# A change to a kernel

A Trainium2 kernel in raw Bass for eight cores. Each change is traced through the code before it is run; then its result is given, and at the end why.

## The inputs

From the reference program:

~~~python
D_MODEL = 1024
BATCH = 8
SEQ = 2048
DEPTH = 1
D_MIX = D_MODEL
CONV_DIM = D_MIX // 2
CONV_KSIZE = 3
SB_HEADS = 8
SB_HEAD_DIM = 64
SB_DIM = SB_HEADS * SB_HEAD_DIM
Q_BLOCK = 128
D_FF = 4 * D_MODEL
N_MOD = 6
EPS = 1e-6
IN_SPLITS = (CONV_DIM, 2 * CONV_DIM, 3 * CONV_DIM,
             3 * CONV_DIM + SB_DIM, 3 * CONV_DIM + 2 * SB_DIM)
D_IN = 3 * CONV_DIM + 3 * SB_DIM
def setup_inputs(seed: int = 0) -> dict:
    key = jax.random.key(seed)
    ks = jax.random.split(key, 20)
    f32 = jnp.float32
    nrm = lambda k, shape, s: jax.random.normal(k, shape, f32) * s
    return {
        "x": nrm(ks[0], (BATCH, SEQ, D_MODEL), 1.0),
        "c": nrm(ks[1], (BATCH, D_MODEL), 1.0),
        "w_ada": nrm(ks[2], (D_MODEL, N_MOD * D_MODEL), D_MODEL ** -0.5),
        "b_ada": nrm(ks[3], (N_MOD * D_MODEL,), 0.01),
        "norm1_g": 1.0 + nrm(ks[4], (D_MODEL,), 0.02),
        "w_in": nrm(ks[5], (D_MODEL, D_IN), D_MODEL ** -0.5),
        "conv_w": nrm(ks[6], (CONV_KSIZE, CONV_DIM), CONV_KSIZE ** -0.5),
        "q_norm_g": 1.0 + nrm(ks[7], (SB_HEAD_DIM,), 0.02),
        "k_norm_g": 1.0 + nrm(ks[8], (SB_HEAD_DIM,), 0.02),
        "conv_out_g": 1.0 + nrm(ks[9], (CONV_DIM,), 0.02),
        "attn_out_g": 1.0 + nrm(ks[10], (SB_DIM,), 0.02),
        "w_out": nrm(ks[11], (D_MIX, D_MODEL), D_MIX ** -0.5),
        "norm2_g": 1.0 + nrm(ks[12], (D_MODEL,), 0.02),
        "w_ff1": nrm(ks[13], (D_MODEL, D_FF), D_MODEL ** -0.5),
        "w_ff2": nrm(ks[14], (D_FF, D_MODEL), D_FF ** -0.5),
    }
~~~

## The kernel

This version passes the check below. Parts that the changes do not touch are left out, as marked.

~~~python
import numpy as np
import ml_dtypes
import concourse.bass as bass
import concourse.mybir as mybir
from contextlib import ExitStack
from concourse.bass_utils import run_bass_kernel_spmd
F32 = mybir.dt.float32
BF16 = mybir.dt.bfloat16
AF = mybir.ActivationFunctionType
ALU = mybir.AluOpType
S = 2048
D = 1024
DIN = 3072
DFF = 4096
EPS = 1e-6
KB = 1024
NV = 96
V_C, V_BADA, V_G1, V_G2, V_CONV, V_GQ, V_GK, V_GMIX = 0, 8, 56, 64, 72, 84, 85, 86
C_ID, C_TRI, C_COMP, C_BLK, C_ONES, C_NEGM = 0, 128, 256, 384, 512, 640
SM_MODT = 0
SM_A1, SM_S1, SM_A2, SM_S2 = 48, 56, 64, 72
SM_SC32 = 80
SM_SS1, SM_RS1, SM_SS2, SM_RS2 = 88, 104, 120, 136
SM_SSM, SM_RSM = 152, 184
SM_HALO = 216
SM_C64, SM_EPS = 250, 251
NTT = 4
UNITS = []
for _i in range(NTT):
    for _c in range(4):
        for _kb in range(4 * _i + 3, -1, -1):
            UNITS.append((_i, _c, _kb))
NU = len(UNITS)
COMPS = [sum(1 for u in UNITS[:n] if u[2] > 0) for n in range(NU + 1)]
LASTU = [n for n, u in enumerate(UNITS) if u[2] == 0]
def qlo_of(n):
    i, c, kb = UNITS[n]
    return max(0, kb - 4 * i) * 128
FSTEPS = [(0, 0), (1, 0), (2, 0), (3, 0)] + [(q, t) for q in (3, 0, 1, 2) for t in (1, 2, 3)]
HALVES = ("Q", "V", "C", "F1", "F2")
ADA_HEAD = (0, 1, 2, 3)
ADA_MID = (6, 7, 8, 9, 4, 5, 10, 11)
GATE = (4, 5, 10, 11)
def on_act(task):
    k = task[0]
    if k == "T":
        return task[1] == 0 and task[2] % 2 == 0
    if k == "N":
        return task[1] > 0 and task[2] % 2 == 0
    if k == "F1":
        return task[1] >= 4
    return False
def apart(task):
    return task[0] == "Q" and task[1] == 0 and task[2] < 4
def group(task):
    return task[:-1] if task[0] in HALVES else task
def filler():
    conv = lambda t: [("C", t, j, p, h) for j in range(4) for p in range(3) for h in range(2)]
    norm = lambda t: [("T", t, kc) for kc in range(8)]
    qk = lambda t, m: [("Q", t, m, 0), ("Q", t, m, 1), ("Q", t, 4 + m, 0), ("Q", t, 4 + m, 1)]
    val = lambda t, m: [("V", t, m, 0), ("V", t, m, 1)]
    out = lambda t: [("O", t, tbi, fh, p) for tbi in range(4) for fh in range(2) for p in range(2)]
    norm2 = lambda t: [("N", t, kc) for kc in range(8)]
    f1 = lambda s: [("F1", s, ffc, h) for ffc in range(8) for h in range(2)]
    f2 = lambda s: [("F2", s, tbi, fh, h) for tbi in range(4) for fh in range(2) for h in range(2)]
    def weave(a, b, n):
        return [x for i in range(max(len(a), len(b)) // n + 1) for x in a[i * n:i * n + n] + b[i * n:i * n + n]]
    q = [("A", ci) for ci in ADA_HEAD] + norm(0)
    q += [("Q", 0, m, h) for h in range(2) for m in range(4)] + [("Q", 0, m, h) for m in range(4, 8) for h in range(2)]
    for m in (3, 2, 1, 0):
        q += val(0, m)
    q += norm(1)
    qkv = lambda t: [x for m in range(4) for x in qk(t, m) + val(t, m)]
    q += weave(qkv(1), conv(0)[:12], 6) + conv(0)[12:] + [("A", 6)] + norm(2) + [("A", 7)]
    q += weave(qkv(2), conv(1)[:12], 6) + conv(1)[12:] + [("A", 8), ("A", 9)] + norm(3)
    q += weave(qkv(3), conv(2)[:6], 6) + [("A", 4)] + conv(2)[6:15] + [("A", 5)] + conv(2)[15:] + [("A", 10)] + conv(3)[:CUT] + out(0)[:8] + [("A", 11)] + out(0)[8:] + conv(3)[CUT:] + norm2(0)
    for s in range(4):
        q += f1(s) + f2(s)
    q += out(1) + out(2) + norm2(1) + out(3) + f1(4) + norm2(2) + f2(4) + f1(5) + norm2(3)
    q += f2(5) + f1(6)
    for s in range(7, 16):
        q += f1(s) + f2(s - 1)
    q += f2(15)
    return q
MM = 0.2155
DMA_RATE = 0.33
TAIL = {"PA": 0.163 + 0.152, "PD": 0.163 + 0.106, "PP": 0.0, "AP": 0.1 + 0.144, "AD": 0.1 + 0.102, "AA": 0.1 + 0.2, "DP": 0.085 + 0.146, "DA": 0.085 + 0.146, "DD": 0.085 + 0.105,
        "PM": 0.3, "AM": 0.3, "DM": 0.2, "MP": 0.0, "MA": 0.0, "MD": 0.0, "MM": 0.0}
SWITCH = {("f", "v"): 0.094, ("v", "s"): 0.121, ("s", "f"): 0.104, ("v", "f"): 0.104, ("f", "s"): 0.1, ("s", "v"): 0.1}
def modes(t):
    if t[0] != "PB":
        return "ff"
    n = t[1]
    first = "v" if avs_of(n) else "s"
    if n >= NU:
        return first + "v"
    return first + ("f" if UNITS[n][2] >= 4 * UNITS[n][0] else "s")
def took(e, t):
    k = t[0]
    if e == "P":
        w = lambda u: (512 - qlo_of(u)) / 512 * MM
        if k == "PA":
            n = t[1]
            return 2 * w(n) + (2 * w(n - 1) if n and UNITS[n - 1][2] > 0 else 0)
        if k == "PB":
            n = t[1]
            s = sum(w(u) for u in avs_of(n))
            if n < NU:
                s += w(n) + (SWITCH["v", "s"] if s else 0)
                if UNITS[n][2] >= 4 * UNITS[n][0]:
                    s += 0.11 + SWITCH["s", "f"]
            return s
        if k == "A":
            return 8 * MM if t[1] in GATE else 0.8
        return {"T": 0.23, "N": 0.23, "QB": MM, "SC": 0.12, "SA": 0.12}.get(k, 4 * MM)
    if e == "A":
        if k in ("AU", "AL", "AR"):
            return {"AU": 0.065, "AL": 0.107, "AR": 0.05}[k] + 0.836e-3 * 2 * (512 - qlo_of(t[1]))
        return {"X": 0.97, "XR": 0.49, "T": 0.68, "Q": 0.5, "QB": 1.3, "RS": 0.5, "NS": 0.97, "NR": 0.5, "N": 0.68, "F1": 0.5}[k]
    if k == "VA":
        return 0.058 + 1.055e-3 * 2 * (512 - qlo_of(t[1]))
    if k == "VY":
        return 0.6
    if k == "VS":
        return 0.345
    if k == "C":
        return (0.6, 0.68, 1.2)[t[3]]
    if k == "CT":
        return (0.39, 0.73, 0.66)[t[3]]
    if k == "F1":
        return 0.61 if on_act(t) else 1.41
    if k == "A":
        return 0.61 if t[1] in GATE else (0.5 if t[1] == 3 else 0.09)
    return {"X": 1.14, "XN": 0.665, "T": 0.455, "QB": 0.665, "V": 0.6, "SC": 0.08, "SA": 0.08, "AF": 0.3, "W": 1.2, "O": 0.67, "NS": 1.15, "NN": 0.67,
            "N": 0.455, "F2": 1.41}[k]
PAIR = False
NA = 2
ALIAS = False
def avs_of(n):
    if not PAIR:
        return [n - 3] if 3 <= n < NU + 3 else []
    return [u for u in (n - 4, n - 3) if 0 <= u < NU] if n % 2 == 0 else []
def pb_of(u):
    return next(n for n in range(u + 3, u + 5) if u in avs_of(n))
PB_END = max(pb_of(u) for u in range(NU)) + 1
def held_for(t):
    k = t[0]
    if k == "C" and t[3] == 2:
        return 0.7
    if k in ("F1", "F2"):
        return 0.7
    return None
def evictor(g):
    k = g[0]
    if k == "Q":
        return "D", ("QB",) + g[1:]
    if k == "QB" or on_act(g):
        return "A", g
    return "D", g
HOLD = 0.0
AGE_A, AGE_D, AGE_S = 1.5, 6.0, 6.0
LOOK = 40
CUT = 18
def plan():
    q = filler()
    U = lambda i, c, kb: UNITS.index((i, c, kb))
    ops, first = {}, {}
    def op(e, t, *pre):
        ops[(e, t)] = [x for x in pre if x is not None]
    Q = ("Q", "V", "C")
    qb = [("QB", t[1], t[2]) for t in q if t[0] == "Q" and t[3] == 1]
    sc = [("SC", t[1], t[2]) for t in q if t[0] == "C" and t[3:] == (2, 1)]
    cs = [t[:-1] for t in q if t[0] == "C" and t[-1] == 1]
    f1 = [t[:-1] for t in q if t[0] == "F1" and t[-1] == 1]
    f2 = [t[:-1] for t in q if t[0] == "F2" and t[-1] == 1]
    ada = ADA_HEAD + ADA_MID
    tile_ops = lambda t, kinds: [("P", x) for x in q if x[0] in kinds and x[1] == t and x[-1] == 1]
    for x in q:
        k = x[0]
        if k in HALVES and x[-1] == 1:
            op("P", x, ("P", x[:-1] + (0,)))
        if k == "A":
            ci = x[1]
            op("P", x, ("M", ("ada", ci)), ("M", ("g1b",)) if ci in (4, 5) else ("M", ("g2b",)) if ci in (10, 11) else None)
            op("D", x, ("P", x))
        if k == "T":
            t, kc = x[1:]
            w = tile_ops(t - 2, Q) if t >= 2 else []
            op("P", x, *[("D", ("XN", t, b)) for b in range(4)], *w, ("P", ("A", 3)) if t == 0 and kc >= 6 else None)
            op("A" if on_act(x) else "D", x, ("P", x), *([("D", ("A", c)) for c in ADA_HEAD]))
        hT = lambda t: [("A" if on_act(("T", t, kc)) else "D", ("T", t, kc)) for kc in range(8)]
        if k == "Q":
            t, it, h = x[1:]
            if h == 0:
                op("P", x, ("M", ("win", 3 + it // 4)), *hT(t))
                if t == 0 and it < 4:
                    ops[("P", x)][0] = ("M", ("win", 3, 0))
            else:
                if t == 0 and it < 4:
                    ops[("P", x)].append(("M", ("win", 3)))
                b = ("QB", t, it)
                n = qb.index(b)
                op("A", x[:-1], ("P", x), ("P", qb[n - 2]) if n >= 2 else None)
                op("P", b, ("A", x[:-1]))
                op("A", b, ("P", b), ("D", qb[n - 2]) if n >= 2 else None)
                op("D", b, ("A", b))
        if k == "V":
            if x[-1] == 0:
                op("P", x, ("M", ("win", 5)), *hT(x[1]))
            else:
                op("D", x[:-1], ("P", x))
        if k == "C":
            t, j, p, h = x[1:]
            g = x[:-1]
            if h == 0:
                op("P", x, ("M", ("win", (1, 2, 0)[p])), *hT(t), *([("D", ("XN", 3, b)) for b in range(4)] if t >= 2 else []))
            else:
                c = ("SC", t, j)
                n = sc.index(c)
                last = sc[n - 1][1:] if n else None
                op("D", g, ("P", x), ("D", (("C", t, j, 0) if p == 1 else ("CT", t, j, 2))) if p else None, ("P", sc[n - 1]) if p == 2 and n else None,
                   ("D", ("C",) + last + (2 if ALIAS else 1,)) if p == 0 and n else None, ("D", ("CT",) + last + (2,)) if p == 1 and n else None)
                if p == 1:
                    for k3 in range(3):
                        op("D", ("CT", t, j, k3), ("D", ("CT", t, j, k3 - 1) if k3 else g), ("D", ("C",) + last + (2,)) if n and not k3 else None)
                if p == 2:
                    op("P", c, ("D", g))
                    op("D", c, ("P", c))
        if k == "O":
            t, tbi, fh, p = x[1:]
            op("P", x, *[("D", ("W", kc)) for kc in range(8)], ("D", ("C", t, 3, 2)) if p == 0 else ("D", ("VY", 4 * t + 3)), ("M", ("x1", t)), ("A", ("RS", t)))
            op("D", x, ("P", x))
            if (fh, p) == (1, 1):
                if t == 0:
                    op("D", ("NS", t, tbi), ("D", x), *tile_ops(2, Q), ("P", ("A", 11)))
                else:
                    op("A", ("NS", t, tbi), ("D", x), ("P", ("F1", 3, 7, 1)))
        if k == "N":
            t, kc = x[1:]
            w = tile_ops(3, Q) if t == 0 else []
            op("P", x, *[("D", ("NN", t, b)) for b in range(4)], ("D", ("AF",)), *w)
            op("A" if on_act(x) else "D", x, ("P", x))
        if k == "F1":
            s, ffc, h = x[1:]
            if h == 0:
                qq, t = FSTEPS[s]
                op("P", x, ("M", ("w1", s if s < 4 else -1, qq)), *[("A" if on_act(("N", t, kc)) else "D", ("N", t, kc)) for kc in range(8)], ("D", ("A", 11)), ("P", f1[f1.index(x[:-1]) - 1] + (1,)) if f1.index(x[:-1]) else None)
            else:
                g = x[:-1]
                n = f1.index(g)
                if on_act(g):
                    op("A", g, ("P", x), ("D", f1[n - 2]), ("M", ("out", 0)), ("A", f1[n - 1]) if on_act(f1[n - 1]) else None)
                op("D", g, ("A", g) if on_act(g) else ("P", x), ("P", ("F2", s - 2, 3, 1, 1)) if s >= 2 else None, ("D", f1[n - 1]) if n else None)
        if k == "F2":
            s, tbi, fh, h = x[1:]
            if h == 0:
                op("P", x, ("M", ("w2", s if s < 4 else -1, FSTEPS[s][0])), *[("D", ("F1", s, f)) for f in range(8)])
            else:
                op("D", x[:-1], ("P", x), ("D", ("A", 10)), ("D", ("A", 11)))
    for t in range(4):
        for b in range(4):
            op("D" if t else "A", ("X", t, b), ("M", ("x", t, b)), ("P", ("T", t - 1, 7)) if t else None)
            op("D", ("XN", t, b), ("A", ("XR", t, b // 2)))
        for p in range(2):
            op("A", ("XR", t, p), ("D" if t else "A", ("X", t, 2 * p)), ("D" if t else "A", ("X", t, 2 * p + 1)))
        op("A", ("RS", t), ("D", ("SC", t, 3)), ("D", ("SA", t, 3)))
        op("A", ("NR", t), *[("A" if t else "D", ("NS", t, b)) for b in range(4)])
        for b in range(4):
            op("D", ("NN", t, b), ("A", ("NR", t)), ("P", ("N", t - 1, 7)) if t else None, ("M", ("out", 0)) if t else None)
    op("D", ("AF",), *[("D", ("A", c)) for c in (6, 7, 8, 9)])
    for kc in range(8):
        op("D", ("W", kc), ("M", ("wo", kc)), ("D", ("A", 4)), ("D", ("A", 5)), *tile_ops(3, ("Q",)))
    for n, (i, c, kb) in enumerate(UNITS):
        op("P", ("PA", n), ("A", ("AL", n)), ("A", ("AR", n - 1)) if n else None, ("P", ("PA", n - 1)) if n else None)
        op("P", ("PB", n), ("A", ("AU", n - 1)) if n else None, ("D", ("QB", i, c)), ("D", ("QB", i, 4 + c)), ("P", ("PB", n - 1)) if n else None)
        op("A", ("AU", n), ("P", ("PB", n)), ("D", ("VA", n - 4)) if n >= 4 else None)
        op("A", ("AL", n), ("A", ("AU", n)), ("P", ("PA", n - 2)) if n >= 3 else None)
        op("A", ("AR", n), ("P", ("PA", n)), ("D", ("VA", n - 2)) if n >= 2 else None)
        op("D", ("VA", n), ("A", ("AR", n)), ("P", ("PB", pb_of(n - NA))) if n >= NA else None)
        if kb == 0:
            m = 4 * i + c
            op("D", ("VS", m), ("D", ("VY", m)), ("P", ("SA",) + divmod(m - 1, 4)) if m else None)
            op("D", ("VY", m), ("P", ("PB", pb_of(n))), *([("D", ("XN", 3, b)) for b in range(4)] if i >= 2 else []),
               *([("D", ("XN", 1, b)) for b in range(4)]), ("D", ("W", 7)) if i == 3 else None)
            op("P", ("SA", i, c), ("D", ("VS", m)))
            op("D", ("SA", i, c), ("P", ("SA", i, c)))
    for n in range(NU, PB_END):
        op("P", ("PB", n), ("P", ("PB", n - 1)))
    for n, (i, c, kb) in enumerate(UNITS):
        pb = ops[("P", ("PB", pb_of(n)))]
        pb.append(("D", ("VA", n)))
        if kb == 4 * i + 3 and n:
            pb.append(("D", ("VY", 4 * i + c - 1)))
        if kb >= 4 * i and c == 0:
            pb.append(("D", ("V", i, kb - 4 * i)))
    dma = {"S": [], "G": []}
    def move(queue, name, mb, *pre):
        op("M", name, *pre)
        dma[queue].append((name, mb))
    for b in range(4):
        move("S", ("x", 0, b), 0.5)
    for b, p in ((0, ("XN", 1, 3)), (1, ("XN", 1, 3)), (2, ("XN", 1, 3)), (3, ("XN", 1, 3))):
        move("S", ("x", 2, b), 0.5, ("D", p))
    for b in range(4):
        move("S", ("x", 3, b), 0.5, ("D", ("XN", 2, b)))
    move("S", ("g1b",), 0.5, ("P", ("T", 3, 7)))
    move("S", ("wo", 0), 0.5, ("P", ("T", 3, 7)))
    move("S", ("wo", 1), 0.5, ("D", ("XN", 3, 2)))
    for kc in range(2, 8):
        move("S", ("wo", kc), 0.5, ("D", ("W", kc - 2)))
    move("S", ("g2b",), 0.5, ("D", ("QB", 3, 7)))
    move("S", ("x1", 0), 2.0, ("D", ("W", 7)), *tile_ops(2, Q))
    move("S", ("x1", 1), 2.0, ("P", ("PB", NU - 1)))
    move("S", ("x1", 2), 2.0, ("P", ("PB", PB_END - 1)), ("M", ("w1", 3, 3)))
    move("S", ("x1", 3), 2.0, ("D", ("VA", NU - 1)))
    move("S", ("out", 0), 2.0, ("D", ("F2", 3, 3, 1)))
    for ci in ADA_HEAD:
        move("G", ("ada", ci), 2.0)
    move("G", ("win", 3, 0), 1.0)
    move("G", ("win", 3), 1.0)
    for f in (4, 5):
        move("G", ("win", f), 2.0)
    for b in range(4):
        move("G", ("x", 1, b), 0.5)
    for f in (1, 2, 0):
        move("G", ("win", f), 2.0)
    move("G", ("ada", 6), 2.0)
    for a, b in zip(ADA_MID[1:7], ADA_MID[:6]):
        move("G", ("ada", a), 2.0, ("P", ("A", b)))
    move("G", ("ada", 11), 2.0, ("P", ("A", 10)))
    move("G", ("w1", 0, 0), 4.0, ("P", ("C", 3, 3, 2, 1)))
    move("G", ("w2", 0, 0), 4.0)
    for f in range(1, 4):
        move("G", ("w1", f, f), 4.0, ("P", ("F1", f - 1, 7, 1)))
        move("G", ("w2", f, f), 4.0, ("P", ("F2", f - 1, 3, 1, 1)))
    op("M", ("w1", -1, 3))
    op("M", ("w2", -1, 3))
    move("G", ("w1", -1, 0), 4.0, *[("P", ("O", 3, 3, 1, 1))])
    move("G", ("w2", -1, 0), 4.0)
    for f, s in ((1, 6), (2, 9)):
        move("G", ("w1", -1, f), 4.0, ("P", ("F1", s, 7, 1)))
        move("G", ("w2", -1, f), 4.0, ("P", ("F2", s, 3, 1, 1)))
    after, left = {}, {}
    for o, pre in ops.items():
        left[o] = len(pre)
        for p in pre:
            assert p in ops, (o, p)
            after.setdefault(p, []).append(o)
    fin, ready = {}, {}
    now = {"P": 5.5, "A": 5.0, "D": 7.0, "S": 2.0, "G": 5.5}
    open_ = {"P": [], "A": [], "D": []}
    order = {"P": [], "A": [], "D": []}
    links = 6.0
    rank = {x: n for n, x in enumerate(q)}
    bank_at = {b: 0.0 for b in range(8)}
    lru = {b: -1 for b in range(8)}
    user, bank, free = {}, {}, {}
    group_open = [None]
    mode = ["f"]
    seq = [0]
    def done(o, at):
        fin[o] = at
        for s in after.get(o, []):
            left[s] -= 1
            if left[s] == 0:
                admit(s)
    def admit(o):
        ready[o] = max([fin[p] + TAIL[p[0] + o[0]] for p in ops[o]] + [0.0])
        if o[0] in open_:
            open_[o[0]].append(o)
# ... lines 371 to 377 left out
    def banks():
        if ("P", ("Q", 0, 7, 1)) not in fin:
            return range(8)
        out = [5, 6, 7]
        if ("A", ("AU", NU - 1)) in fin:
            out = [0, 1] + out
        if ("A", ("AR", NU - 1)) in fin:
            out = [2, 3] + out
        if ("D", ("VY", 15)) in fin:
            out = [4] + out
        return sorted(out)
    INF = 1e9
    def pick_pe():
# ... lines 391 to 404 left out
        else:
            fb = sorted(((bank_at[b], lru[b], b) for b in banks()))
            least = min([max(t0, e[0]) for e in fb])
            if least < INF:
# ... lines 409 to 412 left out
                for r, o in pend:
                    if r > head + LOOK:
                        break
                    if o[1][0] in HALVES and o[1][-1] == 1:
# ... lines 417 to 433 left out
    def pick(e):
# ... lines 435 to 442 left out
        def key(o):
            x = o[1]
            if x[0] in att:
                return (ready[o] - (AGE_A if e == "A" else AGE_D), att[x[0]], x[1])
            if x[0] in slow and e == "D":
                return (ready[o] + AGE_S, 9, 0)
            return (ready[o], 5, 0)
        return t, min(can, key=key)
    while True:
        best = None
        p = pick_pe()
# ... lines 454 to 521 left out
ORDER, BANK, FREE = plan()
# ... lines 523 to 549 left out
FILL, AEV, VEV = count()
ARENA = 207104
A_AT = [94, 96, 188][:NA]
EARLY = {group(x) for x in ORDER["P"][:ORDER["P"].index(("PB", 0))] if x[0] != "PA" and BANK[group(x)] < 5}
assert all(BANK[group(x)] > 4 for x in ORDER["P"][ORDER["P"].index(("PB", 0)):ORDER["P"].index(("PB", NU - 1))] if x[0] not in ("PA", "PB"))
def build(nc):
    di = lambda n, s, d: nc.dram_tensor(n, s, d, kind="ExternalInput").ap()
# ... lines 557 to 565 left out
    out_d = nc.dram_tensor("out", [S, D], F32, kind="ExternalOutput").ap()
    es = ExitStack()
    sb = lambda n, s, d: es.enter_context(nc.sbuf_tensor(n, s, d))
    sem = lambda n: es.enter_context(nc.semaphore(n))
    AR = sb("arena", [128, ARENA // 2], BF16)
# ... lines 571 to 575 left out
    PS = [es.enter_context(nc.psum_tensor("ps%d" % i, [128, 1024], F32)) for i in range(4)]
    def bank(b):
        return PS[b // 2][:, (b % 2) * 512:(b % 2) * 512 + 512]
    def bank_bf(b):
        return PS[b // 2][:, (b % 2) * 512:(b % 2) * 512 + 256].bitcast(BF16)
    def pair(k):
        return PS[k][:].rearrange("p (a b) -> p a b", b=512)
    def view(kb, shape, dt):
        off = int(kb * KB)
        n = 1
        for d_ in shape[1:]:
            n *= d_
        a = AR[:, off // 2:(off + n * (4 if dt == F32 else 2)) // 2]
        if dt == F32:
            a = a.bitcast(F32)
        if len(shape) == 3:
            a = a.rearrange("p (a b) -> p a b", b=shape[2])
        return a
    sm = lambda o, n=1: small[:, o:o + n]
    ident = cbf[:, C_ID:C_ID + 128]
    TRI = cbf[:, C_TRI:C_TRI + 128]
    COMP = cbf[:, C_COMP:C_COMP + 128]
    BLK = cbf[:, C_BLK:C_BLK + 128]
    ONES = cbf[:, C_ONES:C_ONES + 128]
    NEGM = cbf[:, C_NEGM:C_NEGM + 128]
# ... lines 601 to 609 left out
    WIN_AT = {3: 106, 4: 114, 5: 122, 1: 130, 2: 138, 0: 146}
# ... lines 611 to 614 left out
    csb = view(186, [128, 512], F32)
    acc = csb if ALIAS else view(188, [128, 512], F32)
    cu = view(190, [128, 2 + 512], F32)
    ysq = view(192.25, [128, 512], BF16)
# ... lines 619 to 622 left out
    XS_AT = [[40, 44, 48, 52], [56, 60, 64, 68], [48, 52, 64, 68], [48, 52, 64, 68]]
# ... lines 624 to 628 left out
    RING_AT = [122, 186, 130, 138, 40, 48, 56, 64]
# ... lines 630 to 639 left out
    ZP, BP, OB = pair(0), pair(1), 4
# ... lines 641 to 651 left out
    p_z, a_u, a_sp, p_b, a_r, p_comp, v_a, p_o, v_ya, v_yasq = [sem(n) for n in (
        "p_z", "a_u", "a_sp", "p_b", "a_r", "p_comp", "v_a", "p_o", "v_ya", "v_yasq")]
# ... lines 654 to 657 left out
    HEAD_V = max(VEV[evictor(g)[1]] for g in EARLY if evictor(g)[0] == "D")
    HEAD_A = max(AEV[evictor(g)[1]] for g in EARLY if evictor(g)[0] == "A")
# ... lines 660 to 663 left out
    def ring_of(s):
        if s < 4:
            return 0, s + 1
        return {3: (0, 4), 0: (4, 1), 1: (0, 5), 2: (4, 2)}[FSTEPS[s][0]]
# ... lines 668 to 712 left out
        def ada_src(ci):
            return wada_d[:, ci * 512:(ci + 1) * 512].rearrange("(kc p) n -> p kc n", p=128)
        def win_load(f):
            pool.dma_start(out=win[f], in_=win_d[:, f * 512:(f + 1) * 512].rearrange("(kc p) n -> p kc n", p=128)).then_inc(ld_win[f], 16)
        def w1_load(q, h, slot):
            pool.dma_start(out=ring[slot], in_=wff1_d[512 * h:512 * h + 512, q * 1024:(q + 1) * 1024].rearrange("(kc p) n -> p kc n", p=128)).then_inc(ld_ring[slot], 16)
        def w2_load(q, h, slot):
            pool.dma_start(out=ring[slot], in_=wff2_d[q * 1024 + 512 * h:q * 1024 + 512 * h + 512, :].rearrange("(kc p) n -> p kc n", p=128)).then_inc(ld_ring[slot], 16)
# ... lines 721 to 762 left out
    def _(pe):
# ... lines 764 to 783 left out
        def h_ready(t):
            pe.wait_ge(v_ev, max(VEV[("T", t, kc)] for kc in range(8) if not on_act(("T", t, kc))))
            if t == 0:
                pe.wait_ge(a_ev, max(AEV[("T", 0, kc)] for kc in range(0, 8, 2)))
        def fill(task):
# ... lines 789 to 814 left out
            if k == "QB":
                t, it = task[1:]
                bank_free(task)
                pe.wait_ge(a_ev, AEV[("Q", t, it)])
                pe.matmul(bank(BANK[task]), lhsT=BLK, rhs=sq[QBS.index(task) % 2], start=True, stop=True).then_inc(p_fill, 1)
            if k == "V":
                t, tbi, h = task[1:]
# ... lines 822 to 844 left out
            if k == "SC":
# ... lines 846 to 848 left out
                for tbi in range(4):
                    last = pe.matmul(bank(BANK[task])[:, tbi:tbi + 1], lhsT=ysq[:, tbi * 128:(tbi + 1) * 128], rhs=ONES[:, 0:1], start=True, stop=True)
                last.then_inc(p_fill, 1)
            if k == "SA":
# ... lines 853 to 855 left out
                for tbi in range(4):
                    last = pe.matmul(bank(BANK[task])[:, tbi:tbi + 1], lhsT=yasq[:, tbi * 128:(tbi + 1) * 128], rhs=ONES[:, 0:1], start=True, stop=True)
                last.then_inc(p_fill, 1)
            if k == "A":
# ... lines 860 to 921 left out
        def remainders(n):
            qlo = qlo_of(n)
            start = UNITS[n][2] == 4 * UNITS[n][0] + 3
            if n and UNITS[n - 1][2] > 0:
                qp = qlo_of(n - 1)
                pe.wait_ge(a_r, n)
                for h in range(2):
                    last = pe.matmul(BP[:, h, qp:512], lhsT=COMP, rhs=sp_v[(n - 1) % 3][:, h, qp:512], start=False, stop=False, skip_group_check=True)
                last.then_inc(p_comp, 1)
            elif n:
                pe.wait_ge(a_r, n)
            pe.wait_ge(a_sp, n + 1)
            for h in range(2):
                last = pe.matmul(BP[:, h, qlo:512], lhsT=TRI, rhs=sp_v[n % 3][:, h, qlo:512], start=start, stop=False, skip_group_check=True)
            last.then_inc(p_b, 1)
        def weighted(n):
# ... lines 938 to 945 left out
            for h in range(2):
                hh = 2 * c + h
                last = pe.matmul(bank(OB)[64 * h:64 * h + 64, qlo:512], lhsT=v_v[:, kb, hh * 64:(hh + 1) * 64], rhs=a_v[n % NA][:, h, qlo:512],
                                 start=start, stop=kb == 0, tile_position=(0, 64 * h), skip_group_check=True)
            last.then_inc(p_o, 1)
        def scores(n):
# ... lines 952 to 961 left out
            for h in range(2):
                last = pe.matmul(ZP[:, h, qlo:512], lhsT=k_v[64 * h:64 * h + 64, c, kb * 128:(kb + 1) * 128], rhs=q_v[i % 2][64 * h:64 * h + 64, c, qlo:512],
                                 start=True, stop=not diag, tile_position=(64 * h, 0), skip_group_check=True)
            if diag:
                for h in range(2):
                    last = pe.matmul(ZP[:, h, qlo:qlo + 128], lhsT=ident, rhs=NEGM, start=False, stop=True, skip_group_check=True)
            last.then_inc(p_z, 1)
        for x in ORDER["P"]:
# ... lines 970 to 1083 left out
    def _(dve):
# ... lines 1085 to 1249 left out
        for x in ORDER["D"]:
            if x[0] == "VA":
                n = x[1]
                qlo = qlo_of(n)
                if n >= NA:
                    dve.wait_ge(p_o, n - NA + 1)
                dve.wait_ge(a_r, n + 1)
                dve.tensor_tensor(out=a_v[n % NA][:, :, qlo:512], in0=u_v[n % 4][:, :, qlo:512], in1=r_v[n % 2][:, :, qlo:512], op=ALU.mult).then_inc(v_a, 1)
            elif x[0] == "VY":
                m = x[1]
# ... lines 1260 to 1279 left out
def prep_inputs(inputs):
# ... lines 1281 to 1304 left out
    for b in range(x.shape[0]):
# ... lines 1306 to 1311 left out
        vecs[:, V_GQ] = np.tile(f(inputs["q_norm_g"]), 2)
        vecs[:, V_GK] = np.tile(f(inputs["k_norm_g"]), 2)
# ... lines 1314 to 1319 left out
_CACHE = {}
def kernel(**inputs):
    in_maps = prep_inputs(inputs)
    if "nc" not in _CACHE:
        nc = bass.Bass("TRN2", target_bir_lowering=False)
        build(nc)
        _CACHE["nc"] = nc
    nc = _CACHE["nc"]
    res = run_bass_kernel_spmd(nc, in_maps, core_ids=list(range(8)))
    out = np.stack([np.asarray(r["out"], dtype=np.float32) for r in res.results], axis=0)
    return out
~~~

## The check

Each version is built for the chip and then run in the instruction-level simulator with its race detector on. The run must end, and the outputs must be finite and agree with the reference within bounds. A version can fail by a data race, a semaphore race, a deadlock, NaN or inf, wrong values, a read of memory that it has not written, or a refusal by the build. The simulator fills memory that was never written with NaN and refuses most reads of bytes that still belong to an earlier tile. The race detector takes semaphore waits and drains, with what follows from them, as order. Queue order serves between TensorE's matmuls and transposes, except in the row-tile case below; on another engine it does not order a compute instruction's write after an earlier compute instruction's read, whatever the distance. It also counts as data races, when nothing orders them, two engines on one PSUM bank and 32-partition quadrant, reads included; two matmuls from different row tiles of one tiling mode into one bank and quadrant; and two Pool instructions in which different Q7 cores both read or both write the same 16 partitions, the cores being counted from each operand's start partition. A wait on an engine's compute instruction covers its earlier compute instructions. Most reads of SBUF or PSUM bytes last written under another tensor's name are refused, padding included.

## Change 1, to the kernel above

~~~diff
--- before.py
+++ after.py
@@ -133,9 +133,9 @@
         return 0.61 if t[1] in GATE else (0.5 if t[1] == 3 else 0.09)
     return {"X": 1.14, "XN": 0.665, "T": 0.455, "QB": 0.665, "V": 0.6, "SC": 0.08, "SA": 0.08, "AF": 0.3, "W": 1.2, "O": 0.67, "NS": 1.15, "NN": 0.67,
             "N": 0.455, "F2": 1.41}[k]
-PAIR = False
-NA = 2
-ALIAS = False
+PAIR = True
+NA = 3
+ALIAS = True
 def avs_of(n):
     if not PAIR:
         return [n - 3] if 3 <= n < NU + 3 else []
~~~

### Trace

1. There is one hunk with three constants.
 - `PAIR = True`: changes `avs_of`, `pb_of`, and so the place of the weighted matmuls (`p_o`, bank 4) in `ORDER["P"]`.
 - `NA = 3`: `A_AT` becomes `[94, 96, 188]`; the `a_v[n % NA]` slots, the `p_o` wait and the VA prerequisite change.
 - `ALIAS = True`: `acc = csb` at 186 KiB instead of its own view at 188, and one DVE prerequisite in `plan` changes.

2. PAIR, by hand. `avs_of(0)` and `avs_of(2)`: the latter tests -2 and -1, so it is empty. `avs_of(4)=[0,1]`, `avs_of(6)=[2,3]`, `avs_of(80)=[76,77]`, `avs_of(162)=[158,159]`. With NU = 4·(4+8+12+16) = 160, every unit 0..159 occurs once, ascending. `PB_END` = 163, as 159+3 gave before. Chain lengths are 4, 8, 12 and 16, all even, so no pair straddles two heads. The bank 4 start is still placed behind the previous VY by `pb.append(("D", ("VY", 4 * i + c - 1)))`.

3. Can pairing with three slots close a cycle? VA(5) needs weighted(2), in PB(6). PB(6) needs AU(5), VA(2) and VA(3). AU(5) needs VA(1). VA(6) needs weighted(3), also in PB(6). Every edge leads to an earlier unit, and `plan` orders by these edges. No cycle follows from the printed edges; `weighted` is partly left out.

4. The a slots. The wait `dve.wait_ge(p_o, n - NA + 1)` at n=3 is `p_o >= 1`, weighted(0), and 3 % 3 = 0 is the slot that unit 0 used. At n=80 it is 78, covering unit 77, slot 2. At n=159 it is 157, covering unit 156, slot 0. The reader uses `a_v[n % NA]` too. Reuse within the slots closes.

5. ALIAS. Does the first tap overwrite `csb` while C p=1 still reads it? `plan` puts CT 0 behind C p=1. The next p=0 goes behind the last p=2 through `2 if ALIAS else 1`. The DVE semaphore waits for these are in left-out lines, so plan order is shown but the waits are not. This remains unconfirmed. The old bytes 188..190 are no longer `acc`.

6. Who else has 188..190 KiB? An a tile is indexed `[:, h, qlo:512]` with two heads, in bf16: 2·512·2 = 2048 bytes, so slot 2 is 188..190. `cu` starts at 190, so conv does not touch it. `RING_AT = [122, 186, 130, 138, ...]` places ring slot 1 at 186. `w1_load` fills a slot from 512 rows by 1024 columns, rearranged to 4×1024 per partition, 8192 bytes in bf16 (the spacing 122, 130, 138 agrees). Ring slot 1 is therefore 186..194 and contains the whole third a tile.

7. Is ring slot 1 filled only after attention ends? `ring_of(s)` for s < 4 gives base 0, so w1 and w2 of the first steps take slots 0..3, slot 1 included. The modelled gate is `move("G", ("w1", 0, 0), 4.0, ("P", ("C", 3, 3, 2, 1)))`: the last conv group only. That frees the conv buffers 186..193.25, which was the full condition while 188 was `acc`. It names no VA and no `p_o`. The later loads of the first steps wait for F1 and F2 of the previous step, again no VA.

8. Does attention still run then? ACT per full-width unit costs about 0.92 + 0.96 + 0.91 = 2.8 µs in `took`, so 160 units, some narrower, take over 400 µs. The Q, V and C fillers are 96 groups of about 1.7 µs, some 165 µs on PE, next to roughly 190 µs of attention matmuls. Conv 3 therefore ends well before unit 159, and `f1(0)`..`f2(3)` serve as filler for the rest. `("x1", 1)`, used only after them, waits for `PB(NU - 1)`, which fits.

9. In that stretch VA writes slot 2 for n = ..., 152, 155, 158, and weighted(n) reads it. The Pool DMA writes the same bytes, and the F1 matmuls read weights from them. The VA wait names `p_o` and `a_r` only, and neither holds the ring load back. The Trainium skill's DMA page says the completion semaphore is the ordering an author has; none printed holds this load behind the last VA.

10. Could a left-out Pool wait cover it? A wait there for the last `p_o` would hold F1(0)'s weights until weighted(159), while the PE order, planned without that edge, puts F1(0) earlier; PE would then stall. So a hidden wait would turn the race into a deadlock unless `plan` also had the edge, and the printed `move` has none.

11. PSUM: bank 4 and pairs 0 and 1 keep their users; `banks()` still releases 4 only after VY 15. No space growth: 188..190 lies inside ARENA, 207104 bytes. The slot expressions are legal for VectorE and TensorE.

12. Ranking: the overlap of a slot 2 with ring slot 1 is met on essentially every schedule the planner gives. The unconfirmed ALIAS wait comes far behind. Wrong values would follow as well, but the race detector should report the unordered accesses first. The forecast is a data race in SBUF.

Verdict before the run: it fails with a data race (chance of passing: 8 in 100).

### Result

The version failed with a data race.

~~~text
RaceCondition: Single-core race (core 0)
WRITE(arena) without proper synchronization with prior op WRITE(arena) which is DVE instruction #478, but this WRITE is only synchronized with DVE instructions through #476. The current op is SDMA packets on SWDGE queue 0 (qPoolDynamic) engines 0,1,2,3,4,5,6,7,8,9,10,11,12,13,14,15 (#24 on engine 0).
Prior Instruction I-11451 : DVE TensorTensor out=[dt.bfloat16@arena_set+96256:[[103552, 128], [1, 1024]]] in=[dt.float32@arena_set+20480:[[51776, 128], [1, 1024]], dt.float32@arena_set+25088:[[51776, 128], [1, 1024]]] op=AluOpType.mult  update:S[v_a]++1
Current Instruction I-171 :  PL DMACopy out=[dt.bfloat16@arena_set+95232:[[103552, 128], [1024, 4], [1, 1024]]] in=[dt.float32@w_ff1_set+2097152:[[4096, 128], [524288, 4], [1, 1024]]] queue=qPoolDynamic mode=Copy oob_is_err=True cce_op=AluOpType.bypass single_packet=False ant_dge_precooked=False  update:S[ld_ring1]+=16
~~~

## Trying a fix

Steps 6, 7 and 9 found it: element 96256 is 188 KiB, `a_v` slot 2; 95232 is 186 KiB, ring slot 1; w_ff1 offset 2097152 is row 512. `NA = 3` is at fault: gating ring slot 1 on attention would also hold back the filler F1, and no printed line shows free bytes.

~~~diff
--- before.py
+++ after.py
@@ -135,5 +135,5 @@
             "N": 0.455, "F2": 1.41}[k]
 PAIR = True
-NA = 3
+NA = 2
 ALIAS = True
 def avs_of(n):
~~~

With two slots at 94 and 96 KiB, no a tile meets ring slot 1; planner, wait and reader all follow `NA`. Pairing stays acyclic: VA(4) and VA(5) need PB(6), which needs only VA(2), VA(3) and AU(5). The aliased conv likely ran before the reported load without complaint. A left-out wait tuned to another schedule, or a fault later in attention, remains the risk, and it looks small. Chance of passing: 84 in 100.

The patched version passed the check.

The run confirms the cure: slots at 94 and 96 KiB keep a tiles out of the ring, with no order added between attention and the ring load; no chip run was made. Against change 1, `VA(n)` does wait one unit longer on `p_o`, for weighted(n - 2) in place of weighted(n - 3), as in the first version. It also clears `PAIR` and `ALIAS` with two slots. The third slot is given up, and `A_AT` still lists 188 for anyone raising `NA`. "needs only VA(2), VA(3) and AU(5)" is false: `PB(6)` also waits for PB(5), QB and V work. That conv ran earlier was a guess.

## Why change 1 failed

Bytes may change hands only when the new writer is ordered after the last user of the old tenant; for a DMA, the Trainium skill's DMA page puts the wait on the issuing sequencer, because the DMA engines wait on no semaphore. Before the change, both a slots lay at 94 and 96 KiB, and of the printed tiles 188 held `acc`, which retires with conv, and after it ring slot 1. A chip could be harmed too: either write may land last, spoiling an a tile or F1's weights.

The trace in hindsight. Steps 6 and 7 decided it; step 9 named the pair of accesses.

- Step 7, "That frees the conv buffers": the named gate is the TensorE half. `("D", ("C", 3, 3, 2))` and `("P", ("SC", 3, 3))` follow it and still use those buffers. The real Pool wait is left out.
- Step 8, "take over 400 µs": 96 full units at 2.79 and 64 diagonal ones averaging 1.83 give about 385 µs. The conclusion stands.
- Step 3, "Every edge leads to an earlier unit": this is loose. `VA(5)` waits for `PB(6)`, a block with a later index, because pairing puts weighted(2) there. No cycle follows, since the multiplies and the `AU(5)` that `PB(6)` needs do not need `VA(5)`.

Step 10 is a guess about left-out lines; the result shows that no sufficient wait exists. Step 5 left the DVE waits behind `ALIAS` unconfirmed. The patched version keeps `ALIAS = True` and passes, so that doubt is settled for its schedule.

To carry over. When a slot count activates another address of a hand-placed arena, compare its byte range with every other tenant. Where two overlap, check that the later one's first write is ordered, directly or through other waits, after the earlier one's last write and read, and not only after those of the old owner.
